# A change to a kernel

A Trainium2 kernel in raw Bass. Each change is traced through the code before it is run; then its result is given, and at the end why.

## The inputs

From the reference program:

~~~python
D_MODEL = 1024
BATCH = 1
SEQ = 256
DEPTH = 1
DEC_BATCH = 8
DEC_SEQ = 4
PAST_LEN = 1024
PAGE_SIZE = 128
SSD_HEADS = 16
SSD_HEAD_DIM = 64
SSD_WIDTH = SSD_HEADS * SSD_HEAD_DIM
SSD_GROUPS = 2
SSD_STATE = 128
SSD_CHUNK = 128
CONV_WIDTH = 4
CONV_CH = SSD_WIDTH + 2 * SSD_GROUPS * SSD_STATE
ATT_HEADS = 8
ATT_HEAD_DIM = 64
ATT_WIDTH = ATT_HEADS * ATT_HEAD_DIM
MOBA_BLOCK = 256
MOBA_TOPK = 3
MOBA_QBLOCK = 32
REL_BUCKETS = 32
REL_MAX_DIST = 128
MIX_WIDTH = SSD_WIDTH + ATT_WIDTH
SPLIT_IDX = [SSD_WIDTH, SSD_WIDTH + CONV_CH, SSD_WIDTH + CONV_CH + SSD_HEADS,
             SSD_WIDTH + CONV_CH + SSD_HEADS + ATT_WIDTH,
             SSD_WIDTH + CONV_CH + SSD_HEADS + 2 * ATT_WIDTH]
IN_PROJ = SSD_WIDTH + CONV_CH + SSD_HEADS + 3 * ATT_WIDTH
MEM_LEN = 256
CA_HEADS = 4
CA_HEAD_DIM = 128
CA_WIDTH = CA_HEADS * CA_HEAD_DIM
FF = 4 * D_MODEL
EPS = 1e-5
kernel_name = 'hymba_ssd_moba_memory_decoder_step'
~~~

The reference program's inputs, by name, type and shape:

~~~text
x_prompt: float32 [1, 256, 1024]
x_sample: float32 [8, 4, 1024]
cache_k: float32 [1, 80, 128, 8, 64]
cache_v: float32 [1, 80, 128, 8, 64]
cache_mem_k: float32 [1, 8, 256, 4, 128]
cache_mem_v: float32 [1, 8, 256, 4, 128]
state_conv: float32 [1, 8, 3, 1536]
state_ssm: float32 [1, 8, 16, 64, 128]
page_table: int32 [8, 8]
mem_prompt: float32 [1, 256, 1024]
norm_mix: float32 [1, 1024]
w_in: float32 [1, 1024, 4112]
conv_w: float32 [1, 4, 1536]
conv_b: float32 [1, 1536]
dt_bias: float32 [1, 16]
a_log: float32 [1, 16]
d_skip: float32 [1, 16]
ssd_norm: float32 [1, 1024]
rel_bias: float32 [32, 8]
w_out: float32 [1, 1536, 1024]
norm_ca: float32 [1, 1024]
norm_mem: float32 [1, 1024]
w_ca_q: float32 [1, 1024, 512]
w_ca_kv: float32 [1, 1024, 1024]
w_ca_o: float32 [1, 512, 1024]
norm_mlp: float32 [1, 1024]
w_up: float32 [1, 1024, 4096]
w_down: float32 [1, 4096, 1024]
norm_final: float32 [1024]
~~~

## The kernel

This version passes the check below. Parts that the changes do not touch are left out, as marked.

~~~python
import math
from contextlib import ExitStack
import numpy as np
import concourse.bass as bass
from concourse import mybir
F32 = mybir.dt.float32
I32 = mybir.dt.int32
ALU = mybir.AluOpType
ACT = mybir.ActivationFunctionType
AX = mybir.AxisListType
ds = bass.ds
P = 128
D = 1024
DT = D // P
NP_ = 256
NB, NI = 8, 4
NS = NB * NI
T = NP_ + NS
H, DH = 8, 64
# ... lines 20 to 26 left out
PAST = 1024
PAGE = 128
NPAGE = PAST // PAGE
BUCKETS, MAXD = 32, 128
EPS = 1e-5
NEG = -1e30
SLOTS = 4
G = 2
GB = NB // G
# ... lines 36 to 51 left out
def constants():
# ... lines 53 to 62 left out
        for key in range(PAST):
# ... lines 64 to 79 left out
    own = np.full((P, G, NS), NEG, f)
    for g in range(G):
        for tok in range(NS):
            own[(g * GB + b4 == tok // NI) & (tok % NI <= i), g, tok] = 0
    c["mask_own"] = own.reshape(P, G * NS)
# ... lines 85 to 87 left out
    c["pair_of"] = (h // 2 == np.arange(DT)[None, :]).astype(f)
    return c
def make_plan():
    seq = []
    def pair(kind, n):
        seq.append(("tile", kind, n, 0))
        seq.append(("tile", kind, n, 1))
    def tile(kind, n, half):
        seq.append(("tile", kind, n, half))
    def unit(*a):
# ... lines 98 to 121 stand in the diff
    unit("K", 1, 1)
    pair("x", 1)
    unit("K", 1, 2)
    pair("x", 2)
    unit("K", 1, 3)
    item("own", 1)
    pair("x", 3)
    item("probs", 0)
    pair("x", 4)
    unit("ST", 0)
    unit("ST", 1)
    pair("x", 5)
# ... lines 134 to 239 left out
    unit("MV", 1)
    item("heads_end", "cross")
    item("pvend", 3)
    for n in range(4):
        pair("cao", n)
    item("ss", "mlp")
    return seq
SEQ = make_plan()
NORM = {"x": 0, "mem": 1, "ssd": 2, "ca": 3, "mlp": 4}
NORMS = list(NORM)
BLOCK, TILE, UNIT, TURN = {}, {}, {}, {}
for s in SEQ:
# ... lines 252 to 254 left out
        TILE[s[1:4]] = len(TILE)
    elif s[0] == "dt":
        TILE["dt"] = len(TILE)
# ... lines 258 to 264 stand in the diff
        EVICT[s[1:4]] = len(EVICT)
    elif s[0] == "dt":
        EVICT["dt"] = len(EVICT)
    elif s[0] == "ss":
        for kind, name in HELD.items():
            if name == s[1]:
                for half in range(2):
# ... lines 272 to 278 stand in the diff
HEAD0 = {"self": 0, "cross": H}
CHUNKS = [2, 0, 1]
PLACE = {q: p for p, q in enumerate(CHUNKS)}
# ... lines 282 to 286 left out
TURN_KEYS, EVICTOR, PLACE_OF = [], {}, {}
def turn(key, engine=None):
    if engine is None:
        engine = "act" if sum(1 for k in TURN_KEYS if k in FREELY) % 2 == 0 else "dve"
        FREELY.add(key)
    TURN[key] = len(TURN)
    EVICTOR[key] = engine
    PLACE_OF[key] = sum(1 for k in TURN_KEYS if EVICTOR[k] == engine) + 1
    TURN_KEYS.append(key)
FREELY = set()
def plan_turns():
    for c in range(DT):
        turn(("x", c))
# ... lines 300 to 312 stand in the diff
            for g in range(*s[1:]):
                turn(("ktok", g)), turn(("vtok", g))
        elif s[0] == "mtok":
            for g in range(2):
                turn(("mktok", g)), turn(("mvtok", g))
        elif s[0] == "own":
            turn(s)
        elif s[0] == "probs":
            turn(("probs", s[1], 0))
            if s[1] < 2:
                turn(("probs", s[1], 1)), turn(("probs", s[1], 2))
        elif s[0] == "pvend":
            turn(("ohead", s[1]))
        elif s[0] == "cv":
            for i in range(3):
                turn(("cvout", i))
        elif s[0] == "tok":
            q = s[1]
            turn(("dtok", q)), turn(("xtok", q, 0)), turn(("xtok", q, 1)), turn(("btok", q))
# ... lines 332 to 381 left out
def build(nc, I, O, scratch):
    ctx = ExitStack()
    with ctx:
        def sb(name, shape, dt=F32):
            return ctx.enter_context(nc.sbuf_tensor(name, shape, dt))
        def sem(name):
            return ctx.enter_context(nc.semaphore(name))
        ps = ctx.enter_context(nc.psum_tensor("ps", [P, 8, 512], F32))
        ident = sb("ident", [P, P])
# ... lines 391 to 397 left out
        pages = sb("pages", [1, NB * NPAGE], I32)
# ... lines 399 to 401 left out
        wring = sb("wring", [P, SLOTS, 2048])
        wdt = sb("wdt", [P, DT, SH])
        big = sb("big", [P, 2 * 4096 + DT * T])
# ... lines 405 to 416 left out
        mkv = sb("mkv", [P, 2048])
        memkT = mkv[:, 0:1024].rearrange("p (c t) -> p c t", c=4)
        memvtok = mkv[:, 1024:2048].rearrange("p (c t) -> p c t", c=2)
        qs = sb("qs", [P, 4, NB, 32])
        sq, acc, rstd = sb("sq", [P, 2, T]), sb("acc", [P, 2, T]), sb("rstd", [P, T])
        rmem = sb("rmem", [P, NP_])
# ... lines 423 to 431 left out
        biasS = tmp[:, 0:PAST + NS]
        xpad_at, ssd_at = PAST + NS, PAST + NS + XT * XPAD
        xpad = tmp[:, xpad_at:ssd_at].rearrange("p (c t) -> p c t", c=XT)
        memw = tmp[:, xpad_at:xpad_at + 2048].rearrange("p (c t) -> p c t", c=DT)
        vTm = tmp[:, xpad_at + 2048:xpad_at + 3072].rearrange("p (c t) -> p c t", c=4)
# ... lines 437 to 443 stand in the diff
        dts_rows = part(4 * T)
        cvin = part(1536)[0:NB * 3, :]
        CS = tmp[:, 0:1024].rearrange("p (s t) -> p s t", s=2)
# ... lines 447 to 482 left out
        dec = sb("dec", [P, DT, NB + 1])
# ... lines 484 to 486 left out
        xKT = part(2 * 1024).rearrange("p (s b t) -> p s b t", s=2, b=GB)
# ... lines 488 to 492 left out
        fnorm = mkv[:, 0:1024]
# ... lines 494 to 497 left out
        parts = xcf[:, 2048:3200].rearrange("p (s u t) -> p s u t", s=2, u=4)
        vtokf = vtok[:, :, :].rearrange("p g n -> p (g n)")
        hw_sums = [vtokf[:, 576 * i:576 * i + 576].rearrange("p (k t) -> p k t", k=4) for i in range(2)]\
# ... lines 501 to 511 stand in the diff
        ssT = [rhs4[:, 1, :], E4[:, 1, :], ssT2, ebuf] + [bbdf[:, 512 * i:512 * i + 512] for i in range(4)]
        own_raw = sb("own_raw", [P, NS])
        def sm(s, a, b):
            return small[:, 24 * s + a:24 * s + b]
        x_in, ident_in, vec_in, const_in = sem("x_in"), sem("ident_in"), sem("vec_in"), sem("const_in")
        mem_in, cv_in, tab_in, pages_in = sem("mem_in"), sem("cv_in"), sem("tab_in"), sem("pages_in")
        dtw_in, fnorm_in = sem("dtw_in"), sem("fnorm_in")
        bias_in = [sem(f"bias_in{i}") for i in range(2)]
        landed = [sem(f"landed{i}") for i in range(SLOTS)]
        kv_in = [sem(f"kv_in{i}") for i in range(2)]
        dense_ps, dense_out = sem("dense_ps"), sem("dense_out")
        chunk_used = sem("chunk_used")
# ... lines 524 to 530 stand in the diff
        v_used, pv_ps, pv_out, heads_out = sem("v_used"), sem("pv_ps"), sem("pv_out"), sem("heads_out")
        dve_step, act_step, pool_step = sem("dve_step"), sem("act_step"), sem("pool_step")
        phase, stores, cv_out, y0_out, sf_out = sem("phase"), sem("stores"), sem("cv_out"), sem("y0_out"), sem("sf_out")
        st_out = [sem(f"st_out{i}") for i in range(G)]
        kst_out = [sem(f"kst_out{i}") for i in range(5)]
        dt_abs, dt_exp, dt_done, alog_exp = sem("dt_abs"), sem("dt_exp"), sem("dt_done"), sem("alog_exp")
        cg_made = sem("cg_made")
        xw_made, rhs_made, mix_made, cs_made = sem("xw_made"), sem("rhs_made"), sem("mix_made"), sem("cs_made")
        y_used, state_made, cz_made = sem("y_used"), sem("state_made"), sem("cz_made")
        bbd_made, ys_made, ssT_used = sem("bbd_made"), sem("ys_made"), sem("ssT_used")
        z_scaled, z_silu = sem("z_scaled"), sem("z_silu")
        p_scores, p_bound, p_exp, p_probs = sem("p_scores"), sem("p_bound"), sem("p_exp"), sem("p_probs")
        ff_done, fin_root, fin_out = sem("ff_done"), sem("fin_root"), sem("fin_out")
        ws_made, hs_made, fs_made, p1_made, relu_done = sem("ws_made"), sem("hs_made"), sem("fs_made"), sem("p1_made"), sem("relu_done")
# ... lines 545 to 551 stand in the diff
                turned(e, TURN_KEYS[u])
        def in_ps(e, key):
            e.wait_ge(turn_ps, TURN[key] + 1)
        def kv_ready(e, unit):
            n = UNIT[unit]
            e.wait_ge(kv_in[n % 2], sum(KV_DMAS[m] * 16 for m in range(n % 2, n + 1, 2)))
# ... lines 558 to 560 left out
        def tile_done(e, key):
            e.wait_ge(dense_out, EVICT[key] + 1)
        def tile_bank_free(e, key):
            if IN_BANK[key]:
                tile_done(e, IN_BANK[key])
        first_slot = N_BLOCKS % SLOTS
        loads_before = [sum(1 for g in range(N_BLOCKS) if g % SLOTS == (first_slot + j) % SLOTS) for j in range(SLOTS)]
# ... lines 568 to 592 left out
        def _(sp):
            def load_block(g):
                key = BLOCKS[g]
                if g >= SLOTS:
                    sp.wait_ge(dense_ps, TILE[BLOCKS[g - SLOTS] + (1,)] + 1)
                k = K_TILES[key[0]]
                sp.dma_start(wring[:, g % SLOTS, 0:k * 256].rearrange("p (k n) -> p k n", k=k),
                             block_source(*key)).then_inc(landed[g % SLOTS], 16)
            def slot_free(n):
# ... lines 602 to 604 left out
                if old[0] in ("K", "MK"):
                    sp.wait_ge(turn_ps, TURN[(old, 3, 1)] + 1)
                elif old[0] in ("V", "MV"):
                    sp.wait_ge(v_used, V_ORDER[old] + 1)
                else:
                    sp.wait_ge(st_out[old[1]], 16 * GB)
            def load_unit(n):
                u = UNITS[n]
                slot_free(n)
# ... lines 614 to 624 stand in the diff
                        sp.dma_start(dst[:, b], cache[u[1] * GB + b].rearrange("(c p) n -> p c n", p=P))\
                            .then_inc(kv_in[n % 2], 16)
                else:
                    for b in range(GB):
# ... lines 629 to 655 stand in the diff
                sp.dma_start(dst[:, :], I[name]).then_inc(const_in, 16)
# ... lines 657 to 669 stand in the diff
                    if g + SLOTS < N_BLOCKS:
                        load_block(g + SLOTS)
                elif s == ("sums", 0):
                    load_unit(UNIT[("V", 0, 0)])
                elif s == ("seg", 0, 1):
                    load_unit(UNIT[("V", 0, 1)])
                elif s[0] == "unit" and s[1] != "ST" and UNIT[s[1:]] + 2 < len(UNITS):
                    load_unit(UNIT[s[1:]] + 2)
            up, down = I["w_up"], I["w_down"]
            def load_up(n):
                s = chunk_slot(n)
                sp.dma_start(wring[:, s, :].rearrange("p (k n) -> p k n", k=DT),
                             up[:, 256 * n:256 * n + 256].rearrange("(k p) n -> p k n", p=P)).then_inc(landed[s], 16)
            def load_down(m, j):
                s = chunk_slot(N_UP + 4 * m + j)
                sp.dma_start(wring[:, s, :].rearrange("p (k n) -> p k n", k=DT),
                             down[1024 * j:1024 * (j + 1), 256 * m:256 * m + 256].rearrange("(k p) n -> p k n", p=P))\
                    .then_inc(landed[s], 16)
            for n in range(N_UP):
                if n < SLOTS:
                    old = BLOCKS[N_BLOCKS - SLOTS + n]
                    sp.wait_ge(dense_ps, TILE[old + (1,)] + 1)
# ... lines 692 to 701 left out
        def _(pool):
# ... lines 703 to 712 left out
            def add_squares(name, n):
                k = NORM[name]
                for c in range(DT):
                    m = 8 * k + c
                    pool.wait_ge(sq_done, m + 1)
                    a = acc[:, k % 2, 0:n]
                    if c == 0:
                        if name == "ssd":
                            in_ps(pool, ("dtok", CHUNKS[2]))
                        elif k >= 2:
                            in_ps(pool, ("ss", NORMS[k - 2]))
                        pool.tensor_copy(a, sq[:, m % 2, 0:n]).then_inc(acc_done, 1)
                    else:
                        pool.wait_ge(acc_done, m)
                        pool.tensor_tensor(a, a, sq[:, m % 2, 0:n], ALU.add).then_inc(acc_done, 1)
# ... lines 728 to 732 left out
            def load_bias(x):
                for q in range(2):
                    pool.dma_start(biasP[:, x % 2, q], bass.AP(scratch.tensor, x * 512 + q * P, [[1, P], [1, 256]]))\
                        .then_inc(bias_in[x % 2], 16)
            def store_states(h):
                src = kvring[:, UNIT[("ST", h)] % 2].rearrange("p b a (c n) -> p b (a c) n", n=SN)
                turned(pool, ("up", 8 * h + 7))
# ... lines 740 to 747 stand in the diff
                    load_bias(0), load_bias(1)
                elif s[0:2] == ("head", "self") and s[2] + 2 < H:
                    pool.wait_ge(p_bound, s[2] + 1)
# ... lines 751 to 762 left out
                elif s[0] == "hist":
                    in_ps(pool, ("mvtok", 1))
# ... lines 765 to 813 left out
                elif s[0] == "meet":
                    pool.wait_ge(stores, n_stores[0])
                    for done in st_out:
                        pool.wait_ge(done, 16 * GB)
# ... lines 818 to 841 left out
        def _(pe):
            def transposes(key, pieces):
# ... lines 844 to 847 left out
                last.then_inc(turn_ps, 1)
            def transposes_in(key, pieces, n):
# ... lines 850 to 852 left out
                last.then_inc(turn_ps, 1)
            def tile(kind, n, half):
                key, slot = (kind, n, half), BLOCK[(kind, n)] % SLOTS
                first = n == 0 and half == 0
                tile_bank_free(pe, key)
                block_ready(pe, (kind, n))
                if kind == "oa" and first:
                    for x in range(H):
                        turned(pe, ("pv", "self", x))
                    pe.wait_ge(heads_out, 2)
                if kind == "cao" and first:
                    for x in range(CROSS):
                        turned(pe, ("pv", "cross", x))
                    pe.wait_ge(scores_used, 4)
                    pe.wait_ge(heads_out, 4)
                for k in range(K_TILES[kind]):
                    if first and kind == "qk":
                        pe.wait_ge(hw_done, k + 1)
                    elif first and kind == "caq":
                        pe.wait_ge(hw_done, 8 + k + 1)
                    elif first and kind == "m":
                        pe.wait_ge(memw_done, k + 1)
                    elif first and kind == "oz":
                        pe.wait_ge(z_scaled, k + 1)
                    if kind == "m":
                        rhs, width = memw[:, k, :], NP_
                    elif kind == "oz":
                        rhs, width = z[:, k, :], T
                    elif kind in ("oa", "cao"):
                        rhs, width = attT[:, k, :], T
                    else:
                        rhs, width = hw[:, k, :], T
                    w = wring[:, slot, k * 256 + half * P:k * 256 + half * P + P]
                    last = pe.matmul(ps[:, BANK[key], 0:width], w, rhs, start=(k == 0), stop=(k == K_TILES[kind] - 1))
                last.then_inc(dense_ps, 1)
            def k_unit(u):
# ... lines 889 to 896 left out
                for c in range(4):
# ... lines 898 to 900 left out
                    turned(pe, (u, c, 0))
                    turned(pe, (u, c, 1))
                    if c == 0 and not cross and u[1:] == (1, 0):
# ... lines 904 to 910 stand in the diff
                    for b in range(GB):
                        last = pe.matmul(ps[32 * b:32 * b + 32, bk, lo:lo + 256], qs[:, c, u[1] * GB + b, :],
                                         (xKT if cross else KT_)[:, step % 2, b, :], start=(c == 0), stop=(c == 3),
                                         tile_position=(0, 32 * b))
                    last.then_inc(kt_used, 1)
            def v_unit(u):
# ... lines 917 to 919 left out
                first = cross or u[2] == 0
                if first and s:
                    pe.wait_ge(pv_out, s)
                if first:
# ... lines 924 to 945 left out
            def head_scores(kind, x):
                if kind == "self":
# ... lines 948 to 952 left out
                    last.then_inc(turn_ps, 1)
# ... lines 954 to 960 left out
            def head_values(kind, x):
# ... lines 962 to 969 left out
                last.then_inc(turn_ps, 1)
# ... lines 971 to 978 left out
            def tokens(q):
# ... lines 980 to 986 left out
                last.then_inc(turn_ps, 1)
# ... lines 988 to 990 left out
            def sums_and_gram(q):
                off, n = TOKS[q]
                lat, upt = (later, upto) if q < 2 else (later_s, upto_s)
                if q == CHUNKS[0]:
                    bank_free(pe, "dec")
                    pe.matmul(ps[:, bank("dec"), 0:72], head_rows[:, :], psums[:, :, :].rearrange("h c b -> h (c b)"),
                              start=True, stop=True).then_inc(turn_ps, 1)
# ... lines 998 to 1003 left out
                pe.matmul(ps[0:n, bank(key), 32:48], upt[0:n, 0:n], dtA, start=True, stop=True).then_inc(turn_ps, 1)
# ... lines 1005 to 1009 left out
                last.then_inc(turn_ps, 1)
            def segments(q, hg):
# ... lines 1012 to 1015 left out
                pe.matmul(ps[0:n, bank(key), :], (later if q < 2 else later_s)[:, :], rhs4[0:n, hg % 2, :],
                          start=True, stop=True).then_inc(turn_ps, 1)
                if q == 1:
                    key = ("acb", hg)
                    bank_free(pe, key)
                    pe.matmul(ps[:, bank(key), :], ones[:, :], rhs4[:, hg % 2, :], start=True, stop=True)\
                        .then_inc(turn_ps, 1)
            def outputs(q, hg):
# ... lines 1024 to 1040 left out
                last.then_inc(turn_ps, 1)
            def chunk_state(q):
                pe.wait_ge(xw_made, PLACE[q] + 1)
                for g in range(2):
                    key = ("st", q, g)
                    bank_free(pe, key)
                    pe.matmul(ps[:, bank(key), :], btok[:, g * P:(g + 1) * P], xwt[:, g * 512:(g + 1) * 512],
                              start=True, stop=True).then_inc(turn_ps, 1)
# ... lines 1049 to 1057 left out
            def update(k):
# ... lines 1059 to 1061 left out
                pe.matmul(ps[:, bank(key), :], xwt[0:NS, c * P:(c + 1) * P], bbd[0:NS, c // 4, GB * bh:GB * bh + GB, :],
                          start=True, stop=True).then_inc(turn_ps, 1)
            def sample_diagonal():
                n = NS
                pe.wait_ge(mix_made, 1)
                for g in range(2):
                    key = ("yd", g)
                    bank_free(pe, key)
                    for j in range(8):
                        h = 8 * g + j
                        last = pe.matmul(ps[0:n, bank(key), j * 64:(j + 1) * 64], E4[0:n, 0, h * n:(h + 1) * n],
                                         xtok[0:n, h * 64:h * 64 + 64], start=True, stop=True)
                    last.then_inc(turn_ps, 1)
            pe.wait_ge(ident_in, 16)
            pe.wait_ge(x_in, 32)
            for c in range(DT):
# ... lines 1078 to 1080 left out
            for s in SEQ:
                if s[0] == "tile":
                    tile(*s[1:])
                elif s[0] == "tab":
# ... lines 1085 to 1099 stand in the diff
                        pe.wait_ge(scores_used, 2)
                        tile_done(pe, ("caq", 1, 1))
                    head_scores(s[1], 0), head_scores(s[1], 1)
# ... lines 1103 to 1108 left out
                elif s == ("ss", "mlp"):
                    continue
                elif s[0] == "ss":
                    k, n = NORM[s[1]], NP_ if s[1] == "mem" else T
                    pe.wait_ge(acc_done, 8 * k + 8)
                    pe.wait_ge(zeros_made, 4)
                    bank_free(pe, s)
                    pe.matmul(ps[:, bank(s), 0:n], ones[:, :], acc[:, k % 2, 0:n], start=True, stop=True)\
                        .then_inc(turn_ps, 1)
# ... lines 1118 to 1150 left out
                elif s[0] == "ys":
# ... lines 1152 to 1156 left out
                    last.then_inc(turn_ps, 1)
# ... lines 1158 to 1171 left out
                elif s[0] == "unit" and s[1] != "ST":
                    (k_unit if s[1] in ("K", "MK") else v_unit)(s[1:])
                elif s[0] in ("kvtok", "mtok"):
                    kv = s[0] == "kvtok"
                    tile_done(pe, ("v", 1, 1) if kv else ("m", 3, 1))
                    for g in range(*(s[1:] if kv else (0, 2))):
                        off, n = TOKS[g]
                        for name, src in ((("ktok", kT), ("vtok", vT)) if kv else (("mktok", memkT), ("mvtok", vTm))):
                            transposes_in((name, g), [(src[:, c, off:off + n], c * P) for c in range(4)], n)
                elif s[0] == "own":
                    bank_free(pe, s)
                    for b in range(GB):
                        for c in range(4):
                            last = pe.matmul(ps[32 * b:32 * b + 32, bank(s), 0:NS], qs[:, c, s[1] * GB + b, :],
                                             kT[:, c, NP_:T], start=(c == 0), stop=(c == 3), tile_position=(0, 32 * b))
                    last.then_inc(turn_ps, 1)
                elif s[0] == "probs":
                    k = s[1]
                    pe.wait_ge(row_exp, k + 1)
                    if k < 2:
# ... lines 1192 to 1194 left out
                        transposes(("probs", k, 2), [(logits[k][:, PAST:PAST + NS], 0)])
# ... lines 1196 to 1210 left out
            for n in range(N_UP):
# ... lines 1212 to 1223 left out
                if n == 0:
# ... lines 1225 to 1227 left out
                    pe.matmul(ps[:, bank(key), 0:T], ones[:, :], acc[:, 0, 0:T], start=True, stop=True).then_inc(turn_ps, 1)
# ... lines 1229 to 1265 left out
        def turn_targets(key):
            kind = key if isinstance(key, str) else key[0]
            b = bank(key)
            if kind == "vec":
# ... lines 1270 to 1277 stand in the diff
            if kind in ("ktok", "mktok"):
                n = TOKS[key[1]][1]
                return (stage[key[1] % 2][0:n, :] if kind == "ktok" else mstage[0:n, key[1], :]), ps[0:n, b, :]
# ... lines 1281 to 1283 left out
            if kind == "own":
# ... lines 1285 to 1358 left out
        def _(act):
# ... lines 1360 to 1364 left out
            def leave(key):
                if EVICTOR[key] != "act":
                    return
                in_ps(act, key)
                if key == "conv":
                    act.wait_ge(zeros_made, 5)
                    hist = ps[:, bank(key), 0:XT * 24].rearrange("p (c b r) -> p c b r", c=XT, b=NB)
                    for b in range(NB):
                        last = act.activation(xpad[:, :, XS + 7 * b:XS + 7 * b + 3], hist[:, :, b, :], ACT.Copy)
                    last.then_inc(turn_act, 1)
                    return
                if key[0] == "ss":
                    n = NP_ if key[1] == "mem" else T
                    if NORM[key[1]]:
                        act.wait_ge(root_done, NORM[key[1]])
                    act.activation(vv[:, 0:n], ps[:, bank(key), 0:n], ACT.Copy, scale=1.0 / D).then_inc(turn_act, 1)
                    return
                target_free(act, key)
                dst, src = turn_targets(key)
                act.activation(dst, src, ACT.Copy).then_inc(turn_act, 1)
            def square(name, c, src, n):
                m = 8 * NORM[name] + c
                if m >= 2:
                    act.wait_ge(acc_done, m - 1)
                act.activation(sq[:, m % 2, 0:n], src, ACT.Square).then_inc(sq_done, 1)
# ... lines 1390 to 1411 left out
            def scan_sums(q):
                n = TOKS[q][1]
                if q == CHUNKS[0]:
# ... lines 1415 to 1417 left out
                    act.activation(dec[:, :, NB:NB + 1], cols[:, :, NB:NB + 1], ACT.Copy).then_inc(turn_act, 1)
# ... lines 1419 to 1422 left out
                act.activation(ex[0:n, :], ps[0:n, bank(("sums", q)), 0:48], ACT.Exp).then_inc(turn_act, 1)
            def segment_exps(q, hg):
# ... lines 1425 to 1429 left out
                act.activation(E4[0:n, k % 2, :], ps[0:n, bank(key), :], ACT.Exp).then_inc(turn_act, 1)
                if q == 1:
# ... lines 1432 to 1437 left out
                    act.activation(CS[:, hg % 2, :], ps[:, bank(key), :], ACT.Exp).then_inc(turn_act, 1)
# ... lines 1439 to 1444 left out
            turned(act, ("x", DT - 1))
            square("x", DT - 1, h3[:, DT - 1, :], T)
            for s in SEQ:
                if s[0] == "unit" and s[1] in ("K", "MK"):
# ... lines 1449 to 1452 left out
                elif s[0] == "ss":
                    leave(s)
                    k, n = NORM[s[1]], NP_ if s[1] == "mem" else T
# ... lines 1456 to 1458 left out
                    act.activation(rmem[:, :] if s[1] == "mem" else rstd[:, 0:n], vv[:, 0:n], ACT.Sqrt, bias=eps_t[:, 0:1])\
                        .then_inc(root_done, 1)
                elif s[0] in ("kvtok", "mtok"):
                    for g in range(*(s[1:] if s[0] == "kvtok" else (0, 2))):
# ... lines 1463 to 1472 stand in the diff
                elif s[0] == "heads_in":
                    head_exps(s[1], 0), head_exps(s[1], 1)
                elif s[0] == "head":
# ... lines 1476 to 1560 left out
        def _(dve):
# ... lines 1562 to 1570 left out
            def leave(key):
                if EVICTOR[key] != "dve":
                    return
                in_ps(dve, key)
                if key == "conv":
                    dve.wait_ge(zeros_made, 5)
                    hist = ps[:, bank(key), 0:XT * 24].rearrange("p (c b r) -> p c b r", c=XT, b=NB)
                    for b in range(NB):
                        last = dve.tensor_copy(xpad[:, :, XS + 7 * b:XS + 7 * b + 3], hist[:, :, b, :])
                    last.then_inc(turn_dve, 1)
                    return
                if key[0] == "ss":
                    n = NP_ if key[1] == "mem" else T
                    if NORM[key[1]]:
                        dve.wait_ge(root_done, NORM[key[1]])
                    dve.tensor_scalar(vv[:, 0:n], ps[:, bank(key), 0:n], 1.0 / D, None, ALU.mult).then_inc(turn_dve, 1)
                    return
                target_free(dve, key)
                dst, src = turn_targets(key)
                dve.tensor_copy(dst, src).then_inc(turn_dve, 1)
            def scale_tile(dst, src, name, c, signal):
                dve.tensor_scalar(dst, src, vec[:, VEC[name] + c:VEC[name] + c + 1], None, ALU.mult).then_inc(signal, 1)
            def tile_out(kind, n, half):
                key, c = (kind, n, half), 2 * n + half
                b, t = BANK[key], EVICT[key]
                dve.wait_ge(dense_ps, TILE[key] + 1)
                rs = rstd
                if kind == "qk" and c < 4:
                    dve.wait_ge(zeros_made, 4)
                    sides = ((0, slice(0, 64)), (1, slice(64, 128)))
                    for side, r in sides:
                        dve.tensor_tensor(qz[r, side, c, :], ps[r, b, 0:NP_], rs[r, 0:NP_], ALU.mult)
                    for side, r in sides:
                        h = 2 * c + side
                        last = dve.tensor_tensor(
                            qs[r, c, :, h * NI:h * NI + NI], ps[r, b, NP_:T].rearrange("p (b i) -> p b i", b=NB),
                            rs[r, NP_:T].rearrange("p (b i) -> p b i", b=NB), ALU.mult)
                    last.then_inc(dense_out, 1)
                elif kind == "qk":
                    dve.tensor_tensor(kT[:, c - 4, :], ps[:, b, 0:T], rs[:, :], ALU.mult).then_inc(dense_out, 1)
# ... lines 1611 to 1616 stand in the diff
                    dve.tensor_tensor(dst, ps[:, b, 0:NP_], rmem[:, :], ALU.mult).then_inc(dense_out, 1)
                elif kind == "x":
                    dve.tensor_tensor(xpad[:, c, CW - 1:XS], ps[:, b, 0:NP_], rs[:, 0:NP_], ALU.mult)
                    dve.tensor_tensor(xpad[:, c, XS:XPAD].rearrange("p (b r) -> p b r", b=NB)[:, :, CW - 1:],
                                      ps[:, b, NP_:T].rearrange("p (b i) -> p b i", b=NB),
                                      rs[:, NP_:T].rearrange("p (b i) -> p b i", b=NB), ALU.mult).then_inc(dense_out, 1)
                    dve.wait_ge(dense_out, t + 1)
                    conv(c)
                elif kind == "caq":
                    if c == 0:
                        dve.wait_ge(qs_clear, 1)
                    dve.tensor_tensor(qz[:, 0, c, :], ps[:, b, 0:NP_], rs[:, 0:NP_], ALU.mult)
                    dve.tensor_tensor(qs[:, c, :, c * NI:c * NI + NI],
                                      ps[:, b, NP_:T].rearrange("p (b i) -> p b i", b=NB),
                                      rs[:, NP_:T].rearrange("p (b i) -> p b i", b=NB), ALU.mult).then_inc(dense_out, 1)
                elif kind == "oz":
                    step(dve.tensor_tensor(zpart, ps[:, b, 0:T], rs[:, :], ALU.mult))
                    dve.tensor_tensor(h3[:, c, :], h3[:, c, :], zpart, ALU.add).then_inc(dense_out, 1)
                    dve.wait_ge(dense_out, t + 1)
                else:
                    dve.tensor_tensor(h3[:, c, :], h3[:, c, :], ps[:, b, 0:T], ALU.add).then_inc(dense_out, 1)
                    dve.wait_ge(dense_out, t + 1)
                    scale_tile(hw[:, c, :], h3[:, c, :], "norm_ca" if kind == "oa" else "norm_mlp", c, hw_done)
            def conv(c):
# ... lines 1641 to 1650 left out
                dve.scalar_tensor_tensor(xc[:, c, NP_:T].rearrange("p (b i) -> p b i", b=NB), xb, w[3], yb,
                                         ALU.mult, ALU.add).then_inc(conv_done, 1)
# ... lines 1653 to 1697 left out
            def dt_in():
                dve.wait_ge(dense_ps, TILE["dt"] + 1)
                dve.tensor_tensor(d[0], ps[0:SH, BANK["dt"], 0:T], rstd[0:SH, :], ALU.mult).then_inc(dense_out, 1)
# ... lines 1701 to 1713 left out
            def dt_rates():
# ... lines 1715 to 1721 left out
                dve.tensor_tensor(psums[:, :, :], spread(sums[:, :], [SH, DT, NB + 1], 1),
                                  spread(pair_of[:, :], [SH, DT, NB + 1], 2), ALU.mult).then_inc(dt_done, 1)
# ... lines 1724 to 1747 left out
            def scan_sums(q):
# ... lines 1749 to 1757 left out
                dve.tensor_tensor(heads(Gm[0:n, :], 2, P)[:, :, 0:n], heads(ps[0:n, bank(key), 0:256], 2, P)[:, :, 0:n],
                                  spread(upt[0:n, 0:n], [n, 2, n], 1), ALU.mult).then_inc(turn_dve, 1)
# ... lines 1760 to 1779 left out
            def gate(q, hg):
# ... lines 1781 to 1790 left out
                last.then_inc(turn_dve, 1)
# ... lines 1792 to 1794 left out
            def sample_result():
# ... lines 1796 to 1806 left out
                dve.tensor_tensor(yo, yo, ysb, ALU.add).then_inc(ys_made, 1)
            def sample_gate():
# ... lines 1809 to 1814 left out
                last.then_inc(turn_dve, 1)
                turned(dve, "ys")
                dve.tensor_tensor(z[:, :, NP_:T], z[:, :, NP_:T], heads(ybuf[:, 0, :], DT, n), ALU.mult)
            def update(k):
# ... lines 1819 to 1828 left out
                last.then_inc(turn_dve, 1)
            def state():
# ... lines 1831 to 1834 left out
                dve.tensor_tensor(st1, st0, st1, ALU.add).then_inc(state_made, 1)
# ... lines 1836 to 1843 left out
            def head_bound(kind, x):
# ... lines 1845 to 1853 left out
                else:
# ... lines 1855 to 1858 left out
                    dve.scalar_tensor_tensor(PL[:, x % 2], sc, DH ** -0.5, biasP[:, x % 2, :, ::-1],
                                             ALU.mult, ALU.add).then_inc(turn_dve, 1)
# ... lines 1861 to 1887 left out
            for c in range(DT):
# ... lines 1889 to 1891 left out
            for c in range(DT):
                turned(dve, ("x", c))
                scale_tile(hw[:, c, :], h3[:, c, :], "norm_mix", c, hw_done)
            for i, s in enumerate(SEQ):
                if s[0] == "tile":
                    if s[1:] == ("cao", 3, 0):
                        weight_sums(0)
                    if s[1:3] not in HELD:
                        tile_out(*s[1:])
                elif s[0] == "tab":
                    dve.wait_ge(tab_in, 16 * 6)
                    dve.tensor_tensor(rbx.rearrange("p (b h i) -> p b h i", b=GB, h=H),
# ... lines 1904 to 1914 stand in the diff
                    turned(dve, "conv")
                elif s[0] == "ss":
                    if s[1] == "mlp":
# ... lines 1918 to 1920 left out
                    for kind, name in HELD.items():
                        if name == s[1]:
                            tile_out(*kind, 0), tile_out(*kind, 1)
                elif s[0] == "unit" and s[1] in ("K", "MK"):
# ... lines 1925 to 1927 left out
                        cross_bounds(s[2])
                elif s[0] in ("kvtok", "mtok"):
                    for g in range(*(s[1:] if s[0] == "kvtok" else (0, 2))):
# ... lines 1931 to 1941 stand in the diff
                elif s[0] == "head":
                    kind, x = s[1:]
                    if x:
# ... lines 1945 to 1954 left out
                elif s[0] == "own":
# ... lines 1956 to 1990 left out
                elif s[0] == "zsq":
                    for c in (2 * s[1], 2 * s[1] + 1):
                        dve.wait_ge(sq_done, 8 * NORM["ssd"] + c + 1)
# ... lines 1994 to 2067 left out
def kernel(**inputs):
# ... lines 2069 to 2076 left out
    scratch = nc.dram_tensor("bias_rows", (H, 512), F32, kind="Internal").ap()
# ... lines 2078 to 2080 left out
~~~

## The check

Each version is built for the chip and then run in the instruction-level simulator with its race detector on. The run must end, and the outputs must be finite and agree with the reference within bounds. A version can fail by a data race, a semaphore race, a deadlock, NaN or inf, wrong values, a read of memory that it has not written, or a refusal by the build. The simulator fills memory that was never written with NaN and refuses most reads of bytes that still belong to an earlier tile.

## Change 1, to the kernel above

~~~diff
--- before.py
+++ after.py
@@ -98,24 +98,29 @@
         seq.append(("unit",) + a)
     def item(*a):
         seq.append(a)
-    item("memt")
+    tile("qk", 0, 0)
+    item("ss", "x")
+    tile("qk", 0, 1)
+    item("memt", 0)
+    tile("qk", 1, 0)
+    item("memt", 1)
+    tile("qk", 1, 1)
+    item("memt", 2)
+    item("memt", 3)
+    unit("K", 0, 0)
+    item("ss", "mem")
+    pair("qk", 2)
     item("tab")
-    pair("qk", 0)
+    unit("K", 0, 1)
     pair("m", 0)
-    item("ss", "x")
-    pair("qk", 1)
-    item("ss", "mem")
+    unit("K", 0, 2)
     pair("m", 1)
-    unit("K", 0, 0)
-    pair("qk", 2)
-    unit("K", 0, 1)
+    unit("K", 0, 3)
+    pair("qk", 3)
+    item("own", 0)
     pair("m", 2)
-    unit("K", 0, 2)
-    pair("qk", 3)
-    unit("K", 0, 3)
-    item("own", 0)
+    unit("K", 1, 0)
     pair("m", 3)
-    unit("K", 1, 0)
     item("mtok")
     item("hist")
     pair("x", 0)
@@ -258,7 +263,7 @@
     elif s[0] == "unit":
         UNIT[s[1:]] = len(UNIT)
 N_BLOCKS, N_TILES = len(BLOCK), len(TILE)
-HELD = {("qk", 0): "x", ("m", 0): "mem", ("caq", 0): "ca"}
+HELD = {("qk", 0): "x", ("caq", 0): "ca"}
 EVICT, BANK, IN_BANK = {}, {}, {}
 for s in SEQ:
     if s[0] == "tile" and s[1:3] not in HELD:
@@ -272,7 +277,7 @@
                     EVICT[kind + (half,)] = len(EVICT)
 _last = {}
 for t in TILE:
-    BANK[t] = (4, 5)[t[2]] if t[0:2] == ("m", 0) else sum(1 for k in BANK.values() if k < 2) % 2
+    BANK[t] = len(BANK) % 2
     IN_BANK[t] = _last.get(BANK[t])
     _last[BANK[t]] = t
 N_HEADS = {"self": H, "cross": CROSS}
@@ -300,13 +305,16 @@
     turn("vec")
     for s in SEQ:
         if s[0] == "unit" and s[1] in ("K", "MK"):
+            by = "act" if s[1:] in (("K", 1, 1), ("K", 1, 2), ("K", 1, 3)) else None
             for c in range(4):
-                turn((s[1:], c, 0)), turn((s[1:], c, 1))
+                turn((s[1:], c, 0), by), turn((s[1:], c, 1), by)
         elif s[0] == "ss":
             turn(s)
         elif s[0] == "memt":
-            for c in range(DT):
-                turn(("mem", c))
+            turn(("mem", 2 * s[1]), "both"), turn(("mem", 2 * s[1] + 1), "both")
+        elif s[0] == "tab":
+            for i in range(4):
+                turn(("tab", i), "dve")
         elif s[0] == "hist":
             turn("conv")
         elif s[0] == "kvtok":
@@ -437,7 +445,7 @@
         at[0] = ssd_at
         KT_flat = part(2 * 1024)
         KT_ = KT_flat.rearrange("p (s b t) -> p s b t", s=2, b=GB)
-        memin = KT_flat.rearrange("p (g n) -> p g n", g=2)
+        memin = mkv[:, :].rearrange("p (g n) -> p g n", g=2)
         logit0 = part(PAST + NS)
         mstage = part(1024).rearrange("p (s t) -> p s t", s=2)
         ctmp = part(XPAD)
@@ -501,11 +509,12 @@
             + [kT[:, :, HALF * i:HALF * i + HALF] for i in range(2)]
         assert (DT // 2, HALF) == (4, 144)
         rb_tab = sb("rb_tab", [BUCKETS, H])
-        oh_s = big[:, 0:PAST + NS]
-        oh_p = wring[0:BUCKETS, 3, 0:512]
-        mask_p = wring[0:H, 3, 512:1024]
-        rb_row = wring[0:H, 3, 1024:1536]
-        rbx = wring[:, 3, 1536:1664]
+        zf = big[:, 8192:8192 + DT * T]
+        oh_s = zf[:, 0:PAST + NS]
+        oh_p = zf[0:BUCKETS, 1056:1568]
+        mask_p = zf[0:H, 1568:2080]
+        rb_row = mask_p
+        rbx = zf[:, 2080:2208]
         cg = ebuf[:, 0:XT * 27].rearrange("p (c r) -> p c r", c=XT)
         cvo = st01[0:27, 0:XT * P]
         ysb, yo = CS[0:NS, :, :].rearrange("p s t -> p (s t)"), st01[0:NS, 0:1024]
@@ -524,7 +533,7 @@
         turn_ps, turn_act, turn_dve = sem("turn_ps"), sem("turn_act"), sem("turn_dve")
         sq_done, acc_done, root_done, rstd_done = sem("sq_done"), sem("acc_done"), sem("root_done"), sem("rstd_done")
         hw_done, memw_done, zeros_made, qs_clear = sem("hw_done"), sem("memw_done"), sem("zeros_made"), sem("qs_clear")
-        rbx_made, tab_ps, tab_made, rb_out = sem("rbx_made"), sem("tab_ps"), sem("tab_made"), sem("rb_out")
+        rbx_made, rb_out = sem("rbx_made"), sem("rb_out")
         conv_done, silu_done = sem("conv_done"), sem("silu_done")
         kt_used, scores_used = sem("kt_used"), sem("scores_used")
         bounds_made, row_exp = sem("bounds_made"), sem("row_exp")
@@ -545,7 +554,11 @@
         def bank(key):
             return TURN_BANKS[TURN[key] % len(TURN_BANKS)]
         def turned(e, key):
-            e.wait_ge(turn_dve if EVICTOR[key] == "dve" else turn_act, PLACE_OF[key])
+            if EVICTOR[key] == "both":
+                e.wait_ge(sq_done, 8 * NORM["mem"] + key[1] + 1)
+                e.wait_ge(memw_done, key[1] + 1)
+            else:
+                e.wait_ge(turn_dve if EVICTOR[key] == "dve" else turn_act, PLACE_OF[key])
         def bank_free(e, key):
             u = TURN[key] - len(TURN_BANKS)
             if u >= 0:
@@ -614,11 +627,12 @@
                 dst = kvring[:, n % 2]
                 if u[0] in ("K", "V"):
                     cache = I["cache_k"] if u[0] == "K" else I["cache_v"]
-                    first = (u[1] * 4 + u[2]) * 8
-                    with sp.Fori(0, 8) as i:
-                        page = sp.value_load(pages[0:1, ds(i + first, 1)], min_val=0, max_val=cache.shape[0] - 1)
-                        sp.dma_start(big[:, ds(i * 512 + (n % 2) * 4096, 512)],
-                                     cache[ds(page, 1)].rearrange("o p n -> p (o n)")).then_inc(kv_in[n % 2], 16)
+                    for w in range(2):
+                        with sp.Fori(0, GB) as b:
+                            page = sp.value_load(pages[0:1, ds(b * NPAGE + u[1] * GB * NPAGE + 2 * u[2] + w, 1)],
+                                                 min_val=0, max_val=cache.shape[0] - 1)
+                            sp.dma_start(big[:, ds(b * 1024 + (n % 2) * 4096 + w * 512, 512)],
+                                         cache[ds(page, 1)].rearrange("o p n -> p (o n)")).then_inc(kv_in[n % 2], 16)
                 elif u[0] in ("MK", "MV"):
                     cache = I["cache_mem_k"] if u[0] == "MK" else I["cache_mem_v"]
                     for b in range(GB):
@@ -629,27 +643,28 @@
                         sp.dma_start(dst[:, b].rearrange("p a (c n) -> p (a c) n", n=SN),
                                      I["state_ssm"][u[1] * GB + b].rearrange("(c p) n -> p c n", p=P))\
                             .then_inc(kv_in[n % 2], 16)
+            sp.dma_start(ident[:, :], I["ident"]).then_inc(ident_in, 16)
             sp.dma_start(xin[:, 0:2, :], I["x_prompt"].rearrange("(g p) n -> p g n", p=P)).then_inc(x_in, 16)
             sp.dma_start(xin[0:NS, 2, :], I["x_sample"]).then_inc(x_in, 16)
-            sp.dma_start(ident[:, :], I["ident"]).then_inc(ident_in, 16)
             for name in ("norm_mix", "norm_ca", "norm_mem", "norm_mlp", "ssd_norm", "conv_b", "conv_w"):
                 rows = I[name].rearrange("(r n) -> r n", n=P)
                 sp.dma_start(vec_rows[VEC[name]:VEC[name] + rows.shape[0], :], rows).then_inc(vec_in, 16)
+            load_block(0)
+            sp.dma_start(pages[0:1, :], I["page_table"].rearrange("b w -> (b w)").unsqueeze(0)).then_inc(pages_in, 16)
+            load_block(1)
             sp.dma_start(memin, I["mem_prompt"].rearrange("(g p) n -> p g n", p=P)).then_inc(mem_in, 16)
-            load_block(0)
-            sp.dma_start(cvin, I["state_conv"]).then_inc(cv_in, 16)
-            load_block(1)
+            sp.wait_ge(pages_in, 16)
+            load_unit(0)
+            load_block(2)
             sp.dma_start(rb4[:, :], bass.AP(I["rel_bias"].tensor, 0, [[0, NI], [H, BUCKETS], [1, H]])).then_inc(tab_in, 16)
             sp.dma_start(rb_tab[:, :], I["rel_bias"]).then_inc(tab_in, 16)
             sp.dma_start(step_of[:, :], I["step_of"]).then_inc(tab_in, 16)
             sp.dma_start(oh_s, I["onehot_s"]).then_inc(tab_in, 16)
             sp.dma_start(oh_p, I["onehot_p"]).then_inc(tab_in, 16)
             sp.dma_start(mask_p, I["mask_p"]).then_inc(tab_in, 16)
-            load_block(2)
-            sp.dma_start(pages[0:1, :].rearrange("o (k b w) -> o k b w", k=8, b=GB)[:, 0:4],
-                         I["page_table"][0:GB].rearrange("b (k w) -> k b w", w=2).unsqueeze(0)).then_inc(pages_in, 16)
-            sp.dma_start(pages[0:1, :].rearrange("o (k b w) -> o k b w", k=8, b=GB)[:, 4:8],
-                         I["page_table"][GB:NB].rearrange("b (k w) -> k b w", w=2).unsqueeze(0)).then_inc(pages_in, 16)
+            load_unit(1)
+            load_block(3)
+            sp.dma_start(cvin, I["state_conv"]).then_inc(cv_in, 16)
             for dst, name in ((later, "later"), (upto, "upto"), (later_s, "later_s"), (upto_s, "upto_s"),
                               (batch_of, "batch_of"), (place, "place"), (mask_own, "mask_own"),
                               (head_rows, "head_rows"), (pair_of, "pair_of")):
@@ -657,13 +672,6 @@
             for i, name in enumerate(("dt_bias", "a_log", "d_skip")):
                 sp.dma_start(hcol[:, i:i + 1], I[name].rearrange("(h o) -> h o", o=1)).then_inc(const_in, 16)
             sp.dma_start(wdt[:, :, :], w_in[:, IN_DT:IN_DT + SH].rearrange("(k p) n -> p k n", p=P)).then_inc(dtw_in, 16)
-            sp.wait_ge(tab_made, 3)
-            sp.dma_start(scratch, rb_row).then_inc(rb_out, 16)
-            sp.wait_ge(pages_in, 32)
-            sp.wait_ge(rb_out, 16)
-            load_block(3)
-            load_unit(0)
-            load_unit(1)
             for s in SEQ:
                 if s[0] == "tile" and s[3] == 1:
                     g = BLOCK[s[1:3]]
@@ -740,8 +748,11 @@
                 for b in range(GB):
                     store(O["sample_ssm"][h * GB + b].rearrange("(c p) n -> p c n", p=P), src[:, b], st_out[h])
             for s in SEQ:
-                if s[0] == "memt":
+                if s == ("memt", 0):
                     add_squares("mem", NP_)
+                elif s[0] == "tab":
+                    turned(pool, ("tab", 3))
+                    pool.dma_start(scratch, rb_row).then_inc(rb_out, 16)
                 elif s[0] == "bias":
                     turned(pool, ("up", 15))
                     pool.wait_ge(rb_out, 16)
@@ -904,7 +915,6 @@
                         pe.wait_ge(scores_used, 1)
                     if c == 0 and u == ("K", 0, 0):
                         tile_done(pe, ("qk", 1, 1))
-                        tile_done(pe, ("m", 0, 1))
                     if c == 0 and u == ("MK", 0):
                         tile_done(pe, ("caq", 1, 1))
                     bk, lo = (u[1], 0) if cross else (4 + u[2] // 2, 256 * (u[2] % 2))
@@ -1085,15 +1095,18 @@
                     pe.wait_ge(tab_in, 16 * 6)
                     pe.wait_ge(rbx_made, 1)
                     for i, (a, n) in enumerate(((0, 512), (512, 512), (PAST, NS))):
-                        pe.matmul(ps[:, (4, 5, 7)[i], 0:n], rbx, oh_s[:, a:a + n], start=True, stop=True)
-                    pe.matmul(ps[0:H, 1, :], rb_tab[:, :], oh_p, start=True, stop=True).then_inc(tab_ps, 1)
-                    pe.wait_ge(tab_made, 3)
+                        key = ("tab", i)
+                        bank_free(pe, key)
+                        pe.matmul(ps[:, bank(key), 0:n], rbx, oh_s[:, a:a + n], start=True, stop=True).then_inc(turn_ps, 1)
+                    key = ("tab", 3)
+                    bank_free(pe, key)
+                    pe.matmul(ps[0:H, bank(key), :], rb_tab[:, :], oh_p, start=True, stop=True).then_inc(turn_ps, 1)
                 elif s[0] == "hist":
                     pe.wait_ge(cv_in, 16)
                     transposes("conv", [(cvin[:, c * P:(c + 1) * P], c * 24) for c in range(XT)])
                 elif s[0] == "memt":
                     pe.wait_ge(mem_in, 16)
-                    for c in range(DT):
+                    for c in (2 * s[1], 2 * s[1] + 1):
                         transposes(("mem", c), [(memin[:, g, c * P:(c + 1) * P], g * P) for g in range(2)])
                 elif s[0] == "heads_in":
                     if s[1] == "cross":
@@ -1270,8 +1283,9 @@
                 return vec[:, :], ps[:, b, 0:VROWS]
             if kind == "x":
                 return h3[:, key[1], :], ps[:, b, 0:T]
-            if kind == "mem":
-                return memw[:, key[1], :], ps[:, b, 0:NP_]
+            if kind == "tab":
+                i = key[1]
+                return (biasS[:, 512 * i:512 * i + 512], ps[:, b, :]) if i < 2 else (biasS[:, PAST:], ps[:, b, 0:NS])
             if isinstance(kind, tuple):
                 u, c, w = key
                 return (xKT if u[0] == "MK" else KT_)[:, STEP[(u, c)] % 2, 2 * w:2 * w + 2, :], ps[:, b, :].rearrange("p (b t) -> p b t", b=2)
@@ -1463,10 +1477,9 @@
                         for name in (("ktok", "vtok") if s[0] == "kvtok" else ("mktok", "mvtok")):
                             leave((name, g))
                 elif s[0] == "memt":
-                    for c in range(DT):
-                        leave(("mem", c))
-                        turned(act, ("mem", c))
-                        square("mem", c, memw[:, c, :], NP_)
+                    for c in (2 * s[1], 2 * s[1] + 1):
+                        in_ps(act, ("mem", c))
+                        square("mem", c, ps[:, bank(("mem", c)), 0:NP_], NP_)
                 elif s[0] == "own":
                     leave(s)
                     row_exps(s[1])
@@ -1611,6 +1624,8 @@
                 elif kind == "v":
                     dve.tensor_tensor(vT[:, c, :], ps[:, b, 0:T], rs[:, :], ALU.mult).then_inc(dense_out, 1)
                 elif kind == "z":
+                    if c == 0:
+                        dve.wait_ge(rb_out, 16)
                     dve.tensor_tensor(z[:, c, :], ps[:, b, 0:T], rs[:, :], ALU.mult).then_inc(dense_out, 1)
                 elif kind == "m":
                     dst = memkT[:, c, :] if c < 4 else vTm[:, c - 4, :]
@@ -1904,11 +1919,11 @@
                                       rb4[:, :].unsqueeze(1).unsqueeze(3).broadcast_to([P, GB, H, NI]),
                                       step_of[:, :].unsqueeze(1).unsqueeze(1).broadcast_to([P, GB, H, NI]), ALU.mult)\
                         .then_inc(rbx_made, 1)
-                    dve.wait_ge(tab_ps, 1)
-                    dve.tensor_copy(biasS[:, 0:PAST].rearrange("p (a n) -> p a n", a=2), ps[:, 4:6, :]).then_inc(tab_made, 1)
-                    dve.tensor_copy(biasS[:, PAST:], ps[:, 7, 0:NS]).then_inc(tab_made, 1)
-                    dve.tensor_tensor(rb_row, ps[0:H, 1, :], mask_p, ALU.add).then_inc(tab_made, 1)
-                    dve.wait_ge(tab_made, 3)
+                    for i in range(3):
+                        leave(("tab", i))
+                    in_ps(dve, ("tab", 3))
+                    dve.tensor_tensor(rb_row, ps[0:H, bank(("tab", 3)), :], mask_p, ALU.add).then_inc(turn_dve, 1)
+                    turned(dve, ("tab", 3))
                 elif s[0] == "hist":
                     leave("conv")
                     dve.wait_ge(zeros_made, 5)
@@ -1931,11 +1946,9 @@
                         for name in (("ktok", "vtok") if s[0] == "kvtok" else ("mktok", "mvtok")):
                             leave((name, g))
                 elif s[0] == "memt":
-                    for c in range(DT):
-                        leave(("mem", c))
-                        turned(dve, ("mem", c))
-                        dve.wait_ge(sq_done, 8 * NORM["mem"] + c + 1)
-                        scale_tile(memw[:, c, :], memw[:, c, :], "norm_mem", c, memw_done)
+                    for c in (2 * s[1], 2 * s[1] + 1):
+                        in_ps(dve, ("mem", c))
+                        scale_tile(memw[:, c, :], ps[:, bank(("mem", c)), 0:NP_], "norm_mem", c, memw_done)
                 elif s[0] == "heads_in":
                     head_bound(s[1], 0), head_bound(s[1], 1)
                     head_norm(s[1], 0)
~~~

### Trace

1. The hunks, in order.
   - `make_plan`: `memt` becomes four items, `tab` moves after `K 0,0`, and tiles and K units are reordered.
   - `HELD` loses `("m", 0)`. `BANK` becomes `len(BANK) % 2`, so banks 4 and 5 go to no tile.
   - `plan_turns`: mem turns become "both", there are four tab turns on "dve", and K 1,1 to K 1,3 are forced to "act".
   - `memin` moves from `KT_flat` to `mkv`. The table inputs move to `zf`, columns 8192:10496 of `big`.
   - `tab_ps` and `tab_made` go. `turned` gains the "both" case.
   - SP: page order, page loop and preamble order change, and the `scratch` store moves to Pool.
   - PE: tab uses turn banks, and the wait on `("m", 0, 1)` goes.
   - ACT and DVE both read mem transposes straight from PSUM. DVE waits `rb_out` before z.

2. Tile banks. TILE begins qk00, qk01, qk10, qk11, qk20, qk21, m00, m01. `len(BANK) % 2` gives 0,1,0,1,0,1,0,1. The old formula skipped the two m0 tiles, and two is even, so the later parity is unchanged, `"dt"` included. The new expression does not index the string. Tile (qk,1,0) waits for (qk,0,0) in bank 0. Closed.

3. Held tiles. Does splitting qk0 around `("ss","x")` break the count or deadlock? EVICT gives qk00 = 0 and qk01 = 1 at the ss item. DVE runs `tile_out(*kind, 0), tile_out(*kind, 1)` there, waiting `dense_ps` 1 and 2. PE issues the ss matmul and then qk01, which waits only for weights. No cycle. The tile items themselves are skipped on DVE by `if s[1:3] not in HELD`. Tile m0 is evicted at its own position, after `("ss","mem")`, so `rmem` comes first in DVE order. The hidden lines that finish `rmem` already served m1.

4. Turn order. PE increments `turn_ps` by one per key. The plan puts mem 2i and 2i+1 at `memt i`, and the PE loop `for c in (2 * s[1], 2 * s[1] + 1)` agrees. The tab turns 0 to 3 come at the `tab` item, and PE increments four times. DVE increments `turn_dve` three times through `leave` and once on the `rb_row` add, which is four. The "both" keys increment neither eviction semaphore and enter neither PLACE_OF count, since the count compares `EVICTOR[k] == engine`. Closed.

5. Engine parity. Freely assigned turns lose 8 mem turns and 24 K turns, both even, so the turns placed after K 1,3 keep their former engine. The `ss` and `conv` cases exist in both `leave` functions anyway.

6. The "both" release. For c = 0, `sq_done` must reach 9 and `memw_done` 1. For c = 7 they must reach 16 and 8. ACT finishes the eight x squares before the SEQ loop, so 9 can only mean mem 0. Each value follows a completed read of the bank, so the PE overwrite is ordered after both readers.

7. Can the squares stall? ACT's mem square c = 2 has m = 10 and waits `acc_done` 9. Pool enters `add_squares("mem", NP_)` at `("memt", 0)`, and its first copy needs only `sq_done` 9. Square 9 needs `acc_done` 8, from the x sums, whose Pool lines are left out but which `("ss","x")` needed before. The last square, m = 15, needs 14. Pool finishes at 16, and PE's mem sum waits for exactly 16. No cycle.

8. ACT and DVE may read the same mem bank at once: `square("mem", c, ps[:, bank(("mem", c)), ...` and `scale_tile(memw[:, c, :], ps[:, bank(("mem", c)), ...`. Neither waits for the other. By the Trainium skill's PSUM page, a ScalarE read beside a VectorE read of one bank and quadrant raises `PSUM_COLLISION` on silicon. The bytes are not changed by either access, so as memory accesses they do not conflict. Whether the simulator's detector counts two reads of a bank is not settled by the printed lines. This stays open as the main risk.

9. `memin` in `mkv`. The first overwrite is `memkT` by m tile 0. PE's first m tile waits `memw_done` up to 8, after all eight transposes, and DVE waits for that tile's `dense_ps`. All reads of `memin` precede the write. Size is 2 × 1024 = 2048, exactly `mkv`. K 0,0 can now write `KT_` with no memory input beneath it.

10. Tables in `zf`. The ranges are 0:1056, 1056:1568, 1568:2080 and 2080:2208, inside 8 × 288 = 2304 and disjoint. They lie past both kvring slots (0:8192), so early `load_unit(0)` and `load_unit(1)` do not touch them. `rb_row` is `mask_p`: the add reads and writes the same elements at the same positions. The old order needed the `scratch` store finished before block 3 overwrote its source. Now block 3 lands in wring, apart from it.

11. The store and its overwrite. Pool waits `turned(pool, ("tab", 3))`, then issues the DMA with `rb_out` +16. DVE's z tile with c = 0 waits `rb_out` 16 before writing `z`. PE reads of `oh_s` and `oh_p` were seen by DVE through `in_ps`. Pool reaches tab after the mem sums, which do not depend on z. The load of `biasP` waits `rb_out` too. No race and no cycle.

12. Bias values. `biasS` takes 512, 512 and 32 columns from turns 0 to 2, with matching PSUM shapes. Tab still precedes `own 0`. The hidden part of `target_free` is not printed. Bank freedom comes from `bank_free` for each of the four.

13. Pages. The new index is `b*8 + u[1]*32 + 2*u[2] + w`. For unit (1,2), b = 3, w = 1 it is 24+32+4+1 = 61, which is batch 7, page 5. The destination is 3·1024 + 512 within the slot. The old i = 2b+w = 7 gave 3584, the same. The DMAs number 2 × 4 = 8, as before. One full-table load gives `pages_in` 16, which SP waits for before the first `value_load`.

14. Early unit loads. Could `big[:, 0:8192]` still hold `xin`? The lines placing `xin` are left out, as is the head of `slot_free`. Formerly `oh_s` landed in `big[:, 0:1056]` without a wait, so that part was free. The rest cannot be tested.

15. K 0,0 scores. `c == 0` waits for (qk,1,1), so `qs` is complete. Banks 4 and 5 are no longer written by m0 or tab, so the dropped wait on `("m", 0, 1)` has nothing to guard.

16. SP progress. Blocks 0 to 3 are all loaded in the preamble. Block 4 (m1) waits for tile qk01. Unit 2 waits for `turn_ps` of (K00, 3, 1), reached with unit 0 loaded. The PE path to each needs nothing later on SP.

17. Weighing. No certain fault was found. The riskiest new access is the double reader of a mem bank. Its reuse is closed by `e.wait_ge(sq_done, 8 * NORM["mem"] + key[1] + 1)` together with the `memw_done` wait, while the simultaneous reads stay a hardware concern that would show as B if counted. The hidden place of `xin` comes second. A pass is expected.

Verdict before the run: it passes the check (chance of passing: 69 in 100).

### Result

The version failed with a data race.

~~~text
PsumBankConflict: PSUM bank conflict (core 0): DVE READ(ps) and the earlier Activation READ(ps) both use PSUM bank 3, partitions 0-31, and nothing orders them: the earlier instruction is Activation instruction #15 and engine DVE is only synchronized with Activation instructions through #14.
Prior Instruction I-5148 : ACT Activation wait:S[acc_done]>=7 out=[dt.float32@sq_set:[[576, 128], [1, 256]]] in=[dt.float32@ps_set+1536:[[4096, 128], [1, 256]], 0, 1, 0] func=ActivationFunctionType.Square  update:S[sq_done]++1
Current Instruction I-5842 : DVE TensorScalarPtr wait:S[turn_ps]>=11 out=[dt.float32@tmp_set+1056:[[13200, 128], [1, 256]]] in=[dt.float32@ps_set+1536:[[4096, 128], [1, 256]], dt.float32@vec_set+16:[[100, 128], [1, 1]]] op0=AluOpType.mult reverse0=False op1=AluOpType.bypass reverse1=False apply_transpose=False is_tensor_scalar_addr=False is_scalar_tensor_tensor=False is_tensor_tensor_scan=False negate_second_output=False  update:S[memw_done]++1
~~~

## Why change 1 failed

Another version passed the same check. Against the failing version:

~~~diff
--- before.py
+++ after.py
@@ -117,8 +117,9 @@
     pair("m", 1)
     unit("K", 0, 3)
     pair("qk", 3)
+    tile("m", 2, 0)
     item("own", 0)
-    pair("m", 2)
+    tile("m", 2, 1)
     unit("K", 1, 0)
     pair("m", 3)
     item("mtok")
@@ -556,7 +557,6 @@
         def turned(e, key):
             if EVICTOR[key] == "both":
                 e.wait_ge(sq_done, 8 * NORM["mem"] + key[1] + 1)
-                e.wait_ge(memw_done, key[1] + 1)
             else:
                 e.wait_ge(turn_dve if EVICTOR[key] == "dve" else turn_act, PLACE_OF[key])
         def bank_free(e, key):
@@ -1192,6 +1192,7 @@
                         for name, src in ((("ktok", kT), ("vtok", vT)) if kv else (("mktok", memkT), ("mvtok", vTm))):
                             transposes_in((name, g), [(src[:, c, off:off + n], c * P) for c in range(4)], n)
                 elif s[0] == "own":
+                    tile_done(pe, ("qk", 3, 1))
                     bank_free(pe, s)
                     for b in range(GB):
                         for c in range(4):
@@ -1478,7 +1479,7 @@
                             leave((name, g))
                 elif s[0] == "memt":
                     for c in (2 * s[1], 2 * s[1] + 1):
-                        in_ps(act, ("mem", c))
+                        act.wait_ge(memw_done, c + 1)
                         square("mem", c, ps[:, bank(("mem", c)), 0:NP_], NP_)
                 elif s[0] == "own":
                     leave(s)
~~~

The first mem turn is turn 10: eight `x`, `vec`, `("ss", "x")`, then `("mem", 0)`. PE raises `turn_ps` to 11 and releases two readers of bank 3 (offset 1536 = 3 × 512).

ACT runs `in_ps(act, ("mem", c))` and the square into `sq`; its m is 8, hence the printed wait `acc_done` >= 7 (I-5148). DVE runs `in_ps(dve, ("mem", c))` and `scale_tile(memw[:, c, :], ps[:, bank(("mem", c)), 0:NP_], ...)` (I-5842, `turn_ps` >= 11). Neither waits for the other. The "both" case of `turned` holds back only whoever asks for the turn's completion.

The rule is in the message and in the Trainium skill's PSUM page: two engines may not be in one bank and quadrant at once, reads included.

The repair cures it. `act.wait_ge(memw_done, c + 1)` replaces `in_ps` and puts ACT's read after DVE's. `sq_done` then implies `memw_done`, so dropping that wait from `turned` is sound.

A chip would be harmed whenever the reads overlap: the page measures ScalarE-read beside VectorE-read raising `PSUM_COLLISION`, with wrong data for the readers. The kernel before the change had one evicting engine per mem turn, after which both engines worked on `memw` in SBUF.

The trace in hindsight. Step 8 found the pair and the rule and kept them as the main risk, but discounted them: "The bytes are not changed by either access, so as memory accesses they do not conflict." The PSUM page contradicts the comfort in this, since colliding reads mostly return wrong data, and the check reports the PSUM bank conflict as a data race. The two `in_ps` lines for one key were enough to forecast a data race. Step 17's "No certain fault was found" follows from that error. Step 6 checked only reuse by PE.

No step visited `own 0` for `kT`. The item now follows `pair("qk", 3)` directly, and its printed PE code has only `bank_free(pe, s)` before reading `kT[:, c, NP_:T]`. That wait concerns an earlier turn, so nothing printed orders the read after DVE's eviction of `("qk", 3, 1)`. Formerly `unit("K", 0, 3)` and its `turned` waits stood between. This is likely a second race, not run; the passing version closes it with `tile_done(pe, ("qk", 3, 1))`.

To carry over. When a change lets ScalarE and VectorE both read a matmul or transpose result straight from PSUM, look for a wait between the two readers, because two reads of one bank and quadrant already conflict. When items are reordered, find again the wait that orders each consumer after its last producer.
